# A change to a kernel

A Trainium2 kernel in raw Bass. Each change is traced through the code before it is run; then its result is given, and at the end why.

## The inputs

From the reference program:

~~~python
D_MODEL = 1024
BATCH = 1
SEQ = 512
DEPTH = 1
CHUNK = 64
EPS = 1e-6
ATT_HEADS = 16
ATT_KV_HEADS = 2
HEAD_DIM = 64
ATT_GROUP = ATT_HEADS // ATT_KV_HEADS
ATT_WIDTH = ATT_HEADS * HEAD_DIM
KV_WIDTH = ATT_KV_HEADS * HEAD_DIM
WINDOW = 128
WINDOW_CHUNKS = WINDOW // CHUNK
KEY_BLOCK = (WINDOW_CHUNKS + 1) * CHUNK
ROPE_DIM = HEAD_DIM // 4
ROPE_THETA = 500000.0
SG_BLOCK = 128
SG_GROUPS = 8
SG_WIDTH = 1024
SG_GROUP_WIDTH = SG_WIDTH // SG_GROUPS
N_BRANCHES = 2
IN_SIZES = [ATT_WIDTH, KV_WIDTH, KV_WIDTH, ATT_WIDTH,
            SG_WIDTH, SG_WIDTH, SG_WIDTH,
            N_BRANCHES * D_MODEL]
IN_WIDTH = int(sum(IN_SIZES))
IN_SPLITS = [int(s) for s in np.cumsum(IN_SIZES)[:-1]]
N_META = 16
D_MIX = D_MODEL
D_POOL = D_MIX // 4
POOL_WINDOWS = (2, 4, 8, 16)
POOL_GROUPS = len(POOL_WINDOWS)
POOL_GW = D_POOL // POOL_GROUPS
D_CONV = D_MIX // 4
CONV_K = 31
D_RNN = D_MIX - D_POOL - D_CONV
RG_HEADS = 8
RG_HD = D_RNN // RG_HEADS
RG_CONV_K = 4
RG_C = 8.0
def setup_inputs(seed=0):
    out = dict(first_inputs(seed))
    for name, value in second_inputs(seed + 1).items():
        if name != "x":
            out[name + "_2"] = value
    return out
def setup_inputs(seed=0):
    import zlib
    import numpy as np
    out = dict(_drawn_inputs(seed))
    spreads = {}
    factors = {'b_merge': 23.925,
     'att_sinks': 48.332,
     'sg_ln_g': 8.0,
     'sg_ln_b': 40.453,
     'convb_dw_b_2': 5.869,
     'convb_ln_g_2': 3.67,
     'convb_ln_b_2': 8.0,
     'rg_b_a_2': 62.499,
     'rg_b_x_2': 42.084,
     'sg_b': 3.02}
    for name, (base, spread) in spreads.items():
        noise = np.random.default_rng([zlib.crc32(name.encode()), seed]).standard_normal(out[name].shape)
        drawn = base * np.exp(spread * noise) if base else spread * noise
        out[name] = __import__('jax').numpy.asarray(drawn.astype(out[name].dtype))
    for name, factor in factors.items():
        out[name] = (out[name] * factor).astype(out[name].dtype)
    return out
~~~

## The kernel

This version passes the check below. Parts that the changes do not touch are left out, as marked.

~~~python
import concourse.bass as bass
from concourse import mybir
from contextlib import ExitStack
F32 = mybir.dt.float32
R32 = mybir.dt.float32r
ALU = mybir.AluOpType
ACT = mybir.ActivationFunctionType
AX = mybir.AxisListType
D = 1024
S = 512
NM = 16
SM = S + NM
EPS = 1e-6
KT = D // 128
class Queues:
    def __init__(self, sems):
        self.sems = sems
        self.count = {k: 0 for k in sems}
        self.items = {k: [] for k in sems}
        self.items["sp"] = []
        self.seen = {k: {} for k in self.items}
    def wait(self, eng, *events):
        for ev in events:
            if ev is None:
                continue
            sem, v = ev
            if self.seen[eng].get(sem.name, 0) >= v:
                continue
            self.seen[eng][sem.name] = v
            self.items[eng].append(lambda e, sem=sem, v=v: e.wait_ge(sem, v))
    def op(self, eng, fn, *events, signal=True):
        self.wait(eng, *events)
        if not signal:
            self.items[eng].append(fn)
            return None
        self.count[eng] += 1
        sem = self.sems[eng]
        self.items[eng].append(lambda e: fn(e).then_inc(sem, 1))
        return (sem, self.count[eng])
    def dma(self, eng, out, in_, sem, *events):
        s, box = sem
        self.wait(eng, *events)
        box[0] += 16
        self.items[eng].append(lambda e: e.dma_start(out, in_).then_inc(s, 16))
        return (s, box[0])
def build(nc, t):
    with ExitStack() as ctx:
        def sb(name, shape, dt=F32):
            return ctx.enter_context(nc.sbuf_tensor(name, shape, dt))
        def new_sem(name):
            return ctx.enter_context(nc.semaphore(name))
        def dsem(name):
            return (new_sem(name), [0])
        q = Queues({k: new_sem("s_" + k) for k in ("pe", "act", "dve", "pool")})
        T = lambda fn, *w, **k: q.op("pe", fn, *w, **k)
        A = lambda fn, *w, **k: q.op("act", fn, *w, **k)
        V = lambda fn, *w, **k: q.op("dve", fn, *w, **k)
        G = lambda fn, *w, **k: q.op("pool", fn, *w, **k)
        Fm = sb("Fm", [128, 4, 4224])
        Ah = sb("Ah", [128, 4224], R32)
        Al = sb("Al", [128, 4224], R32)
        Hh = sb("Hh", [128, 8, 512], R32)
        Hl = sb("Hl", [128, 8, 512], R32)
        M = sb("M", [128, 5120], R32)
        NRAW, NW = 2, 3
# ... lines 66 to 68 left out
        P = sb("P", [128, 2048])
        ident = sb("ident", [128, 128])
# ... lines 71 to 73 left out
        NT = 7
        tmp = sb("tmp", [128, NT, SM])
        metaT = sb("metaT", [128, 8, 16])
        vec = sb("vec", [128, 160])
        sm = sb("sm", [128, 224])
        ps = ctx.enter_context(nc.psum_tensor("ps", [128, 8, 512], F32))
        F1, F2, F3, F4 = (Fm[:, i, 0:4096].rearrange("p (k n) -> p k n", k=8) for i in range(4))
        A8h = Ah[:, 0:4096].rearrange("p (k n) -> p k n", k=8)
        A8l = Al[:, 0:4096].rearrange("p (k n) -> p k n", k=8)
        AMh = Ah[:, :].rearrange("p (k n) -> p k n", k=8)
        AMl = Al[:, :].rearrange("p (k n) -> p k n", k=8)
        def f(ap):
            return ap.bitcast(F32)
# ... lines 87 to 99 left out
        sinkb = sm[:, 0:16]
        def load(dst, src, name):
            return q.dma("sp", dst, src, dsem(name))
        bank_free = [None] * 8
# ... lines 104 to 147 left out
        def cols(nm, r0, c0, n, kk=8, per=2):
            for c in range(n):
                tiles.extend((len(blocks), i, per) for i in range(per))
                blocks.append((nm, r0, c0 + 1024 // kk * per * c, kk, per))
# ... lines 152 to 179 left out
        def raw_block(b):
            _, _, _, kk, per = blocks[b]
            return raw[:, b % NRAW].rearrange("p k n -> p (k n)")[:, 0:1024 * per].rearrange("p (k n) -> p k n", k=kk)
        def load_block():
            b = fed[0]
            nm, r0, c0, kk, per = blocks[b]
            src = t[nm][0][r0:r0 + 128 * kk, c0:c0 + 1024 // kk * per].rearrange("(k p) n -> p k n", p=128)
            used = raw_used[b - NRAW] if b >= NRAW else None
            raw_ev.append(q.dma("sp", raw_block(b), src, d_raw[b % NRAW], used))
            fed[0] += 1
        def feed(upto):
            while fed[1] < min(upto, len(tiles)):
                j = fed[1]
                b, i, per = tiles[j]
                while fed[0] < min(b + NRAW, len(blocks)) and fed[0] - NRAW < len(raw_used):
                    load_block()
                s, kk = j % NW, blocks[b][3]
                n = 1024 // kk
                src = raw_block(b)[:, :, i * n:i * n + n]
                used = w_used[j - NW] if j >= NW else None
                eh = A(lambda e, s=s, src=src, kk=kk: e.activation(wtile(whi, s, kk), src, ACT.Copy), raw_ev[b], used)
                hi_ev.append(eh)
                lo_ev.append(G(lambda e, s=s, src=src, kk=kk: e.tensor_tensor(
                    wtile(wlo, s, kk), src, f(wtile(whi, s, kk)), ALU.subtract), eh))
                if i == per - 1:
                    raw_used.append(lo_ev[-1])
                fed[1] += 1
        def wtile(w, s, kk):
            return w[:, s].rearrange("p k n -> p (k n)").rearrange("p (k n) -> p k n", k=kk)
        at = [0]
        bgs, late = [], []
        def tick():
            for g in list(bgs):
                if next(g, bgs) is bgs:
                    bgs.remove(g)
        def start(g):
            if next(g, bgs) is not bgs:
                bgs.append(g)
        def ended(g):
            while True:
                try:
                    next(g)
                except StopIteration as end:
                    return end.value
        def late_tick():
            for g in list(late):
                if next(g, late) is late:
                    late.remove(g)
        def finish(g):
            for _ in g:
                pass
            for gs in (bgs, late):
                if g in gs:
                    gs.remove(g)
        def product(groups, xh, xl, kev, ks=range(8), kk=8, first=True, last=True):
            j = at[0]
            at[0] += 1
# ... lines 237 to 242 left out
            evs = []
            for g, banks in enumerate(groups):
                if first:
                    q.wait("pe", *[bank_free[bk] for bk, _, _ in banks])
                for n, (k, w, x) in enumerate(order):
                    q.wait("pe", *kev[k])
                    if w is wlo:
                        q.wait("pe", lo_ev[j])
                    for i, (bk, c0, c1) in enumerate(banks):
                        def mm(e, w=w, x=x, bk=bk, c0=c0, c1=c1, k=k, g=g,
                               st=(first and n == 0), sp=(last and n == len(order) - 1)):
                            wt = wtile(w, s, kk)[:, k % kk, 128 * g:128 * g + 128]
                            return e.matmul(ps[:, bk, 0:c1 - c0], wt, x[:, k, c0:c1], start=st, stop=sp)
                        ev = T(mm, signal=(n == len(order) - 1 and i == len(banks) - 1))
                evs.append(ev)
            w_used.append(ev)
# ... lines 259 to 261 left out
        def one_bank(n=3):
            b = rot[0] % n
            rot[0] += 1
            return b
        def two_banks():
            b = 2 * (rot[0] % 2)
            rot[0] += 1
            return b
        tmp_free = {i: None for i in range(NT)}
        def new_tmp():
            s = next(iter(tmp_free))
            return s, tmp_free.pop(s)
        def release(s, ev):
            tmp_free[s] = ev
        e_x = []
# ... lines 277 to 281 left out
        e_rope = load(rope, t["c_rope"], "d_rope")
        e_sink = load(sinkb, sink_src.broadcast_to([128, 16]), "d_sink")
        em = T(lambda e: e.transpose(ps[:, 3, 0:8], rows[0][0:8], ident[0:8, 0:8]), e_gr, e_id)
        e_gn = V(lambda e: e.tensor_copy(g_n, ps[:, 3, 0:8]), em)
        bank_free[3] = e_gn
        hev = []
        for k in range(8):
            bk = 4 + k % 4
            for i in range(4):
                ev = T(lambda e, k=k, i=i, bk=bk: e.transpose(ps[:, bk, 128 * i:128 * i + 128],
                                                             xn[:, i, 128 * k:128 * k + 128], ident[:]),
                       e_x[k // 4], e_id, bank_free[bk], signal=(i == 3))
            eh = A(lambda e, k=k, bk=bk: e.activation(Hh[:, k], ps[:, bk, :], ACT.Copy, scale=g_n[:, k:k + 1]), ev,
                   e_gn)
            el = V(lambda e, k=k, bk=bk: e.scalar_tensor_tensor(Hl[:, k], ps[:, bk, :], g_n[:, k:k + 1],
                                                               f(Hh[:, k]), ALU.mult, ALU.subtract), eh)
            bank_free[bk] = el
            hev.append([el])
        feed(2)
        scr = P[:, 1024:2048]
        ss = sm[:, 16:20]
        e_ss = []
        for i in range(4):
            e_ss.append(A(lambda e, i=i: e.activation(scr, xn[:, i, :], ACT.Square, accum_out=ss[:, i:i + 1]), e_x[1],
                          *e_ss[-1:]))
        rr = sm[:, 20:24]
        e1 = V(lambda e: e.tensor_scalar(rr, ss, 1.0 / D, EPS, ALU.mult, ALU.add), e_ss[-1])
        e2 = V(lambda e: e.reciprocal(rr, rr), e1)
        e_r = A(lambda e: e.activation(rr, rr, ACT.Sqrt), e2)
        def spread(dst, r, bank, e_rr):
            s, fr = new_tmp()
            d4 = tmp[:, s, 0:512].rearrange("p (i n) -> p i n", i=4)
            idb = ident[:].rearrange("p (o n) -> p o n", o=1).broadcast_to([128, 4, 128])
            rb = r.rearrange("p (i o) -> p i o", o=1).broadcast_to([128, 4, 128])
            ed = V(lambda e: e.tensor_tensor(d4, idb, rb, ALU.mult), e_rr, e_id, fr)
            yield
            em = T(lambda e: e.matmul(ps[:, bank, :], ones[:], tmp[:, s, 0:512], start=True, stop=True), ed, e_ones,
                   bank_free[bank])
            release(s, em)
            if dst is None:
                return em
            ec = V(lambda e: e.tensor_copy(dst, ps[:, bank, :]), em)
            bank_free[bank] = ec
            return ec
        def scaled(out, bk, R, e_mm, *w):
            ev = V(lambda e: e.tensor_tensor(out, ps[:, bk, :], R, ALU.mult), e_mm, *w)
            bank_free[bk] = ev
            return ev
        def single(xh, xl, kev, ks=range(8), nb=4):
            bk = one_bank(nb)
            return bk, product([[(bk, 0, 512)]], xh, xl, kev, ks)[0]
        def h_product(nb=4):
            return single(Hh, Hl, hev, nb=nb)
        RB = Rb[:, 0:512]
        kdh = M[:, 0:1024].rearrange("p (g n) -> p g n", g=2)
        kdl = M[:, 1024:2048].rearrange("p (g n) -> p g n", g=2)
        vv = M[:, 2048:3072].rearrange("p (t g n) -> p t g n", t=4, g=2)
        pth = M[:, 3072:4096].rearrange("p (k n) -> p k n", k=2)
        ptl = M[:, 4096:5120].rearrange("p (k n) -> p k n", k=2)
        def split(dh, dl, src, *w):
            ea = A(lambda e: e.activation(dh, src, ACT.Copy), *w)
            return V(lambda e: e.tensor_tensor(dl, src, f(dh), ALU.subtract), ea)
        ropes = [0]
        def rotate(bk, em, done):
            s, fr = new_tmp()
            e0 = scaled(tmp[:, s, 0:512], bk, RB, em, e_Rb, fr)
            yield
            pb = 4 + ropes[0] % 4
            ropes[0] += 1
            ep = T(lambda e: e.matmul(ps[:, pb, :], perm, tmp[:, s, 0:512], start=True, stop=True),
                   e0, e_perm, bank_free[pb])
            s2, fr = new_tmp()
            ea = V(lambda e: e.tensor_tensor(tmp[:, s2, 0:512], ps[:, pb, :], rope[:, 1, :], ALU.mult),
                   ep, e_rope, fr)
            bank_free[pb] = ea
            eb = V(lambda e: e.tensor_tensor(tmp[:, s, 0:512], tmp[:, s, 0:512], rope[:, 0, :], ALU.mult), ep)
            ec = V(lambda e: e.tensor_tensor(tmp[:, s, 0:512], tmp[:, s, 0:512], tmp[:, s2, 0:512], ALU.add), ea, eb)
            release(s2, ec)
            done(s, ec)
        k_ev = []
        def k_done(s, er):
            bgs.append(k_split(s, er))
        def k_split(s, er):
            for g in range(2):
                o, x = 64 * g, 64 - 64 * g
                ea = V(lambda e, g=g, o=o: e.tensor_copy(kdh[o:o + 64, g], tmp[o:o + 64, s, 0:512]), er)
                eb = V(lambda e, g=g, o=o: e.tensor_tensor(kdl[o:o + 64, g], tmp[o:o + 64, s, 0:512],
                                                           f(kdh[o:o + 64, g]), ALU.subtract), ea)
                if g == 1:
                    release(s, eb)
                ec = V(lambda e, g=g, o=o, x=x: e.tensor_copy(kdh[x:x + 64, g], f(kdh[o:o + 64, g])), ea)
                ed = V(lambda e, g=g, o=o, x=x: e.tensor_copy(kdl[x:x + 64, g], f(kdl[o:o + 64, g])), eb)
                k_ev.extend([ec, ed])
                yield
        q_ev = {}
        qs = (A8h, A8l)
        def q_done(k):
            def done(s, er):
                q_ev[k] = []
                for b in range(2):
                    o, x, y = 64 * b, 64 - 64 * b, qs[b]
                    ea = A(lambda e, y=y, o=o: e.activation(y[o:o + 64, k], tmp[o:o + 64, s, 0:512], ACT.Copy), er)
                    q_ev[k].append(V(lambda e, y=y, o=o, x=x: e.tensor_tensor(
                        y[x:x + 64, k], tmp[o:o + 64, s, 0:512], f(y[o:o + 64, k]), ALU.subtract), ea))
                release(s, q_ev[k][1])
            return done
        got = {}
        def v_turn(bk, em):
            s, fr = new_tmp()
            e0 = scaled(tmp[:, s, 0:512], bk, RB, em, e_Rb, fr)
            yield
            for i in range(4):
                ev = T(lambda e, i=i: e.transpose(ps[:, 6, 128 * i:128 * i + 128], tmp[:, s, 128 * i:128 * i + 128],
                                                  ident[:]), e0, bank_free[6], signal=(i == 3))
            release(s, ev)
            pv = ps[:, 6, :].rearrange("p (t g n) -> p t g n", t=4, g=2)
            ea = V(lambda e: e.tensor_copy(vv[:, :, :, 0:64], pv), ev)
            got["v"] = V(lambda e: e.tensor_tensor(vv[:, :, :, 64:128], pv, f(vv[:, :, :, 0:64]), ALU.subtract), ea)
            bank_free[6] = got["v"]
        def meta_steps():
            mss = sm[0:16, 24:25]
            e0 = A(lambda e: e.activation(P[0:16, 1024:2048], mt, ACT.Square, accum_out=mss), vs_["meta"])
            e1 = V(lambda e: e.tensor_scalar(mss, mss, 1.0 / D, EPS, ALU.mult, ALU.add), e0)
            e2 = V(lambda e: e.reciprocal(mss, mss), e1)
            e3 = A(lambda e: e.activation(mss, mss, ACT.Sqrt), e2)
            md = sm[0:16, 26:42]
            e4 = V(lambda e: e.tensor_scalar(md, ident[0:16, 0:16], mss, None, ALU.mult), e3)
            yield
            for k in range(8):
                T(lambda e, k=k: e.transpose(ps[:, 7, 16 * k:16 * k + 16], mt[:, 128 * k:128 * k + 128],
                                             ident[0:16, 0:16]), vs_["meta"], bank_free[7], signal=False)
            e5 = T(lambda e: e.matmul(ps[:, 7, 128:144], ones[0:16, :], md, start=True, stop=True), e4)
            V(lambda e: e.tensor_copy(metaT[:].rearrange("p k n -> p (k n)"), ps[:, 7, 0:128]), e5)
            rm = sm[:, 42:58]
            got["meta"] = V(lambda e: e.tensor_copy(rm, ps[:, 7, 128:144]), e5)
            bank_free[7] = got["meta"]
        def first_factors():
            nonlocal e_Rb
            yield
            e_Rb = yield from spread(RB, rr, 3, e_r)
        e_Rb = None
        start(first_factors())
        b1, m1 = h_product(3)
        b2, m2 = h_product(3)
        b3, m3 = h_product(3)
        start(rotate(b1, m1, k_done))
        start(v_turn(b2, m2))
        start(rotate(b3, m3, q_done(0)))
        start(vector_rows())
        for k in range(1, 8):
            bk, em = h_product(3)
            start(rotate(bk, em, q_done(k)))
            if k == 6:
                start(meta_steps())
        za_ev = []
        for k in range(8):
            bk, em = h_product(3)
            s, fr = new_tmp()
            e0 = scaled(tmp[:, s, 0:512], bk, RB, em, fr)
            e1 = A(lambda e, s=s, k=k: e.activation(F2[:, k], tmp[:, s, 0:512], ACT.Silu), e0)
            release(s, e1)
            za_ev.append(e1)
        e_v = got["v"]
        e_metaT = got["meta"]
        e_vec = got["vec"]
        def before(evs, what, i):
            return evs[(what, i)] if i >= 0 else None
        Pf = P[:].rearrange("p (u h n) -> p u h n", u=2, h=4)
        s_b = ps[:, 4:6, :].rearrange("p b n -> p (b n)").rearrange("p (h n) -> p h n", h=4)
        p_free = [None, None]
        st = {}
        reach = lambda p: ((0, 0, 64), (64, 0, 128)) if p == 0 else ((0, 0, 192), (64, 64, 256))
        e_p0 = V(lambda e: e.memset(P[:], 0.0), got["meta"], e_ss[-1])
        def at_small(i):
            c = 64 + 24 * (i % 2)
            return [sm[:, c + 4 * n:c + 4 * n + 4] for n in range(5)]
        def at_scores(i):
            p, j = i // 4, i % 4
            g = j // 2
            W = 128 if p == 0 else 256
            k0 = 0 if p == 0 else (p - 1) * 128
            for e2 in range(2):
                for b in range(2):
                    out = ps[:, 4 + b, 256 * e2:256 * e2 + W]
                    lhs = qs[b][:, 2 * j + e2, 128 * p:128 * p + 128]
                    ready = (bank_free[4], bank_free[5], *q_ev[2 * j + e2], *k_ev)
                    T(lambda e, out=out, lhs=lhs: e.matmul(out, lhs, kdh[:, g, k0:k0 + W], start=True, stop=False),
                      *ready, signal=False)
                    ev = T(lambda e, out=out, lhs=lhs: e.matmul(
                        out, lhs, kdl[:, g, k0:k0 + W], start=False, stop=True), signal=(e2 == 1 and b == 1))
            mx, ng, es, _, _ = at_small(i)
            sk = sinkb[:, 4 * j:4 * j + 4].rearrange("p (e b) -> p b e", b=2)
            v4 = lambda a: a.rearrange("p (b e) -> p b e", b=2)
            for o, c0, c1 in reach(p):
                e1 = V(lambda e, o=o, c0=c0, c1=c1: e.tensor_reduce(mx[o:o + 64], s_b[o:o + 64, :, c0:c1], AX.X,
                                                                   ALU.max), ev, before(st, "den", i - 2))
            e2_ = V(lambda e: e.scalar_tensor_tensor(v4(mx), v4(mx), 0.125, sk, ALU.mult, ALU.max), e1, e_sink)
            V(lambda e: e.tensor_scalar(ng, mx, -1.0, None, ALU.mult), e2_)
            st[("m", i)] = V(lambda e: e.tensor_tensor(v4(es), sk, v4(mx), ALU.subtract), e2_)
        def at_exp(i):
            p, u = i // 4, i % 2
            _, ng, es, rs, _ = at_small(i)
            e0 = e_p0
            if i in (4, 5):
                e0 = V(lambda e: e.memset(Pf[64:128, u, :, 0:64], 0.0), p_free[u])
            for h in range(4):
                for o, c0, c1 in reach(p):
                    e5 = A(lambda e, h=h, o=o, c0=c0, c1=c1: e.activation(
                        Pf[o:o + 64, u, h, c0:c1], s_b[o:o + 64, h, c0:c1], ACT.Exp, bias=ng[o:o + 64, h:h + 1],
                        scale=0.125, accum_out=rs[o:o + 64, h:h + 1]), st[("m", i)], e0,
                        p_free[u])
            bank_free[4] = bank_free[5] = e5
            st[("e", i)] = A(lambda e: e.activation(es, es, ACT.Exp))
        def at_norm(i):
            u, W = i % 2, 128 if i < 4 else 256
            _, _, es, rs, rd = at_small(i)
            e7 = V(lambda e: e.tensor_tensor(rd, rs, es, ALU.add), st[("e", i)])
            e8 = V(lambda e: e.reciprocal(rd, rd), e7)
            rb = rd.rearrange("p (h o) -> p h o", o=1).broadcast_to([128, 4, W])
            st[("p", i)] = G(lambda e: e.tensor_tensor(Pf[:, u, :, 0:W], Pf[:, u, :, 0:W], rb, ALU.mult), e8)
            st[("den", i)] = st[("p", i)]
        def at_turn(i):
            p, u = i // 4, i % 2
            nk = 1 if p == 0 else 2
            for k in range(nk):
                for h in range(4):
                    ev = T(lambda e, k=k, h=h: e.transpose(ps[:, 6 + k, 128 * h:128 * h + 128],
                                                           Pf[:, u, h, 128 * k:128 * k + 128], ident[:]),
                           st[("p", i)], bank_free[6 + k], signal=(k == nk - 1 and h == 3))
            p_free[u] = ev
            ea = A(lambda e: e.activation(pth[:, 0:nk], ps[:, 6:6 + nk, :], ACT.Copy), ev, before(st, "pv", i - 1))
            eb = V(lambda e: e.tensor_tensor(ptl[:, 0:nk], ps[:, 6:6 + nk, :], f(pth[:, 0:nk]), ALU.subtract), ea)
            bank_free[6] = bank_free[7] = eb
            st[("pt", i)] = eb
        def at_pv(i):
            p, j = i // 4, i % 4
            g = j // 2
            nk = 1 if p == 0 else 2
            n = 0
            for k in range(nk):
                kt = p if p == 0 else p - 1 + k
                for b in (pth, ptl):
                    n += 1
                    ev = T(lambda e, b=b, k=k, kt=kt, n=n: e.matmul(ps[:, 3, :], vv[:, kt, g, :], b[:, k, :],
                                                                    start=(n == 1), stop=(n == 2 * nk)),
                           st[("pt", i)], e_v, bank_free[3], signal=(n == 2 * nk))
            st[("pv", i)] = ev
            s, fr = new_tmp()
            o2 = tmp[0:64, s, 0:512]
            ea = A(lambda e: e.activation(o2, ps[64:128, 3, :], ACT.Copy), ev, fr)
            half_sum = []
            for b in range(2):
                x = slice(256 * b, 256 * b + 256)
                half_sum.append(V(lambda e, b=b, x=x: e.tensor_tensor(
                    tmp[64 * b:64 * b + 64, s, x], ps[0:64, 3, x], tmp[0:64, s, x], ALU.add), ea))
            bank_free[3] = half_sum[1]
            for b in range(2):
                src = tmp[64 * b:64 * b + 64, s, 256 * b:256 * b + 256].rearrange("p (e n) -> p e n", e=2)
                dst = F2[64 * b:64 * b + 64, 2 * j:2 * j + 2, 128 * p:128 * p + 128]
                ev = V(lambda e, src=src, dst=dst: e.tensor_tensor(dst, src, dst, ALU.mult), half_sum[b],
                       za_ev[2 * j], za_ev[2 * j + 1])
            release(s, ev)
            st[("o", i)] = ev
        def attention():
            for i in range(19):
                if 1 <= i < 17:
                    at_norm(i - 1)
                if i < 16:
                    at_scores(i)
                if i >= 3:
                    at_pv(i - 3)
                if 2 <= i < 18:
                    at_turn(i - 2)
                if i < 16:
                    at_exp(i)
                yield
        at_g = attention()
        start(at_g)
        vs_ev, u_ev, zs_ev = [], [], []
        for dst, evs in ((F3, vs_ev), (F4, u_ev)):
            for k in range(8):
                bk, em = h_product(3)
                evs.append(scaled(dst[:, k], bk, RB, em, *q_ev[7], e_vec))
        aev = []
        for k in range(8):
            bk, em = h_product(3)
            if k == 1:
                finish(at_g)
            if k >= 2:
                for i in ([0, 1], [2, 3], [4], [5], [6], [7])[k - 2]:
                    aev.append([split(A8h[:, i], A8l[:, i], F2[:, i], st[("o", 15)], st[("pv", 15)])])
            zs_ev.append(scaled(F1[:, k], bk, RB, em, hev[7][0]))
            for buf, evs in ((F3, vs_ev), (F4, u_ev)):
                evs[k] = A(lambda e, k=k, buf=buf: e.activation(buf[:, k], buf[:, k], ACT.Gelu), evs[k])
        zu_ev = []
        for k in range(8):
            e1 = A(lambda e, k=k: e.activation(F1[:, k], F1[:, k], ACT.Silu), zs_ev[k])
            zu_ev.append(V(lambda e, k=k: e.tensor_tensor(F4[:, k], F4[:, k], F1[:, k], ALU.mult), e1, u_ev[k]))
        F2f = F2.rearrange("p k n -> p (k n)")
        gbc, bbc, bsb, wraw = (F2f[:, 1024 * i:1024 * i + 1024] for i in range(4))
        wsem = dsem("d_sg")
        row = lambda ap: ap.rearrange("(a n) -> a n", a=1).broadcast_to([128, 1024])
        q.dma("sp", wraw.rearrange("p (g j) -> p g j", g=8), t["sg_w"][0].rearrange("g i j -> i g j"), wsem, aev[7][0])
        q.dma("sp", gbc, row(t["sg_ln_g"][0]), wsem)
        q.dma("sp", bbc, row(t["sg_ln_b"][0]), wsem)
        e_sgl = q.dma("sp", bsb, row(t["sg_b"][0].rearrange("g i -> (g i)")), wsem)
        wth = M[:, 0:1024]
        wtl = M[:, 1024:2048]
        vnh = M[:, 2048:3072]
        vnl = M[:, 3072:4096]
        def sg_weights():
            e0 = V(lambda e: e.memset(f(wth), 0.0), st[("pv", 15)])
            e1 = V(lambda e: e.memset(f(wtl), 0.0), e0)
            for g in range(8):
                ev = T(lambda e, g=g: e.transpose(ps[:, 6 + g // 4, 128 * (g % 4):128 * (g % 4) + 128],
                                                  wraw[:, 128 * g:128 * g + 128], ident[:]),
                       e_sgl, bank_free[6], bank_free[7], signal=(g == 7))
            w4 = ps[:, 6:8, :].rearrange("p b (g i) -> p (b g) i", i=128)
            h4 = wth.rearrange("p (g i) -> p g i", i=128)
            l4 = wtl.rearrange("p (g i) -> p g i", i=128)
            for p0, p1, c0 in ((0, 64, 0), (64, 128, 64)):
                ea = V(lambda e, p0=p0, p1=p1, c0=c0: e.tensor_copy(h4[p0:p1, :, c0:], w4[p0:p1, :, c0:]), ev, e1)
                eb = V(lambda e, p0=p0, p1=p1, c0=c0: e.tensor_tensor(l4[p0:p1, :, c0:], w4[p0:p1, :, c0:],
                                                                      f(h4[p0:p1, :, c0:]), ALU.subtract), ea)
            bank_free[6] = bank_free[7] = eb
            return eb
        sg = {}
        def sg_block(i):
            for k in range(8):
                ev = T(lambda e, k=k: e.transpose(ps[:, 4 + k // 4, 128 * (k % 4):128 * (k % 4) + 128],
                                                  F3[:, k, 128 * i:128 * i + 128], ident[:]),
                       vs_ev[k], bank_free[4], bank_free[5], signal=(k == 7))
            sg["turned"] = ev
            st6 = sm[:, 112:124].rearrange("p (a s) -> p a s", a=2)
            mv = sm[:, 124:126]
            vn = P[:, 0:1024]
            vb = ps[:, 4:6, :].rearrange("p b n -> p (b n)")
            V(lambda e: e.bn_stats(st6[:, 0], ps[:, 4, :]), ev)
            e1 = V(lambda e: e.bn_stats(st6[:, 1], ps[:, 5, :]))
            e2 = V(lambda e: e.bn_aggr(mv, sm[:, 112:124]), e1)
            e3 = V(lambda e: e.tensor_scalar(mv[:, 1:2], mv[:, 1:2], EPS, None, ALU.add), e2)
            e4 = V(lambda e: e.reciprocal(mv[:, 1:2], mv[:, 1:2]), e3)
            yield
            e5 = A(lambda e: e.activation(mv[:, 1:2], mv[:, 1:2], ACT.Sqrt), e4)
            e6 = V(lambda e: e.tensor_scalar(vn, vb, mv[:, 0:1], mv[:, 1:2], ALU.subtract, ALU.mult), e5,
                   before(sg, "n", i - 1), p_free[0], p_free[1])
            bank_free[4] = bank_free[5] = e6
            yield
            e7 = V(lambda e: e.tensor_tensor(vn, vn, gbc, ALU.mult), e6, e_sgl)
            e8 = V(lambda e: e.tensor_tensor(vn, vn, bbc, ALU.add), e7)
            yield
            sg[("n", i)] = split(vnh, vnl, vn, e8, before(sg, "m", i - 1))
            yield
            for g in range(8):
                c = slice(128 * g, 128 * g + 128)
                o = slice(128 * (g % 4), 128 * (g % 4) + 128)
                for n, (a, b) in enumerate(((vnh, wth), (vnh, wtl), (vnl, wth))):
                    ev = T(lambda e, a=a, b=b, c=c, o=o, g=g, n=n: e.matmul(ps[:, 6 + g // 4, o], a[:, c], b[:, c],
                                                                            start=(n == 0), stop=(n == 2)),
                           sg[("n", i)], sg["w"], bank_free[6], bank_free[7], signal=(g == 7 and n == 2))
            sg[("m", i)] = ev
            mixed = ps[:, 6:8, :].rearrange("p b n -> p (b n)")
            t1 = P[:, 1024:2048]
            e1 = V(lambda e: e.tensor_tensor(t1, mixed, bsb, ALU.add), ev, before(sg, "u", i - 1))
            bank_free[6] = bank_free[7] = e1
            u = F4[:, :, 128 * i:128 * i + 128]
            sg[("u", i)] = G(lambda e: e.tensor_tensor(u, u, t1.rearrange("p (g i) -> p g i", g=8), ALU.mult), e1,
                             zu_ev[7])
        def spatial():
            sg["w"] = sg_weights()
            yield
            for i in range(4):
                late.append(sg_block(i))
                yield
                yield
        sg_g = spatial()
        def gate(col, dst=None, *w):
            bk, em = h_product()
            s, fr = new_tmp()
            e0 = scaled(tmp[:, s, 0:512], bk, RB, em, fr)
            out = tmp[:, s, 0:512] if dst is None else dst
            e1 = A(lambda e, s=s, out=out: e.activation(out, tmp[:, s, 0:512], ACT.Sigmoid, bias=bm[:, col:col + 1]),
                   e0, e_vec, *w)
            if dst is not None:
                release(s, e1)
            return s, e1
        y_ev = []
        for n in range(0, 8, 2):
# ... lines 670 to 672 left out
            for m in range(2):
                bk, em = single(A8h, A8l, aev)
                s, e1 = gates[m]
                ev = scaled(F1[:, n + m], bk, tmp[:, s, 0:512], em, e1, zu_ev[n + m])
                release(s, ev)
                y_ev.append(ev)
        e_att = em
# ... lines 680 to 687 left out
        def small_weights():
            e0 = V(lambda e: e.memset(P[:, 0:1280], 0.0), sg[("u", 3)])
            sem = dsem("d_sw")
            for a, nm in enumerate(("rg_w_a_2", "rg_w_x_2")):
                for h in range(2):
                    src = t[nm][0].rearrange("(c h) i j -> h i c j", h=2)[h]
                    q.dma("sp", wab[64 * h:64 * h + 64, a, :, 64 * h:64 * h + 64], src, sem, e0)
            for h in range(2):
                src = t["pool_w_2"][0].rearrange("(c h) i j -> h i c j", h=2)[h]
                q.dma("sp", wpl[64 * h:64 * h + 64, :, 64 * h:64 * h + 64], src, sem)
            ev = q.dma("sp", wpw, t["convb_pw_w_2"][0].rearrange("(c p) n -> p c n", p=128), sem)
            for _ in range(3):
# ... lines 700 to 706 left out
        for n in range(8):
            _, e1 = gate(8 + n, F3[:, n], sg["turned"])
            gs_ev.append(e1)
            aev.append([split(A8h[:, n], A8l[:, n], F4[:, n], sg[("u", 3)], e_att)])
        e_gs = w_used[-1]
        e_sw = got["sw"]
        xt_ev = []
        def x_again():
            for k in range(8):
                bk = 4 + k % 2
                for i in range(4):
                    ev = T(lambda e, k=k, i=i, bk=bk: e.transpose(ps[:, bk, 128 * i:128 * i + 128],
                                                                 xn2[:, i, 128 * k:128 * k + 128], ident[:]),
                           e_x2, bank_free[bk], signal=(i == 3))
                ec = A(lambda e, k=k, bk=bk: e.activation(F4[:, k], ps[:, bk, :], ACT.Copy), ev, aev[k][0])
                bank_free[bk] = ec
                xt_ev.append(ec)
                yield
        def decay():
            a = [sm[:, 150 + 4 * i:154 + 4 * i] for i in range(6)]
            e0 = V(lambda e: e.tensor_scalar(a[0], lam, -1.0, None, ALU.mult), e_vec)
            e1 = V(lambda e: e.tensor_tensor(a[1], lam, a[0], ALU.min), e0)
            e2 = A(lambda e: e.activation(a[1], a[1], ACT.Exp), e1)
            e3 = V(lambda e: e.tensor_scalar(a[2], a[1], 2.0, None, ALU.add), e2)
            e4 = V(lambda e: e.reciprocal(a[2], a[2]), e3)
            e5 = V(lambda e: e.tensor_tensor(a[1], a[1], a[2], ALU.mult), e4)
            e6 = V(lambda e: e.tensor_tensor(a[2], a[1], a[1], ALU.mult), e5)
            ev = V(lambda e: e.tensor_scalar(a[3], a[2], 1.0 / 17, 1.0 / 15, ALU.mult, ALU.add), e6)
            for d in (13, 11, 9, 7, 5, 3, 1):
                ev = V(lambda e: e.tensor_tensor(a[3], a[3], a[2], ALU.mult), ev)
                ev = V(lambda e, d=d: e.tensor_scalar(a[3], a[3], 1.0 / d, None, ALU.add), ev)
            ev = V(lambda e: e.tensor_tensor(a[3], a[3], a[1], ALU.mult), ev)
            e7 = V(lambda e: e.tensor_scalar(a[0], a[0], 0.0, None, ALU.max), e1)
            ev = V(lambda e: e.scalar_tensor_tensor(a[3], a[3], 2.0, a[0], ALU.mult, ALU.add), ev, e7)
            V(lambda e: e.tensor_scalar(a[4], a[3], -8.0, None, ALU.mult), ev)
            return a[4], a[5], V(lambda e: e.tensor_scalar(a[5], a[3], 8.0, None, ALU.mult), ev)
# ... lines 743 to 745 left out
        for n in range(8):
            bk, em = single(A8h, A8l, aev)
            s, fr = new_tmp()
            e0 = scaled(tmp[:, s, 0:512], bk, F3[:, n], em, gs_ev[n], fr)
# ... lines 750 to 758 left out
        e0 = V(lambda e: e.tensor_tensor(tm, metaT[:], mg, ALU.mult), e_metaT, e_vec, fr)
# ... lines 760 to 765 left out
        e_gf2 = V(lambda e: e.tensor_tensor(gf2, g_f, g_f, ALU.mult), e_vec)
        def square_sum(src, n, weighted, *w):
            dst = sq[n % 2] if n else sq[2]
            free = sq_free[n % 2] if n else acc_ev
# ... lines 770 to 808 left out
        def pair_product(b=None):
            b = two_banks() if b is None else b
            return b, product([[(b, 0, 264), (b + 1, 264, SM)]], AMh, AMl, u2ev)[0]
        half = lambda ap: ap.rearrange("p (b n) -> p b n", b=2)
        def pair_scaled(out, b, em, *w):
            src = ps[:, b:b + 2, 0:264]
            ev = V(lambda e: e.tensor_tensor(half(out), src, half(Rb[:]), ALU.mult), em, got["R2"], *w)
            bank_free[b] = bank_free[b + 1] = ev
            return ev
# ... lines 818 to 983 left out
        def rg_conv(c):
            e = A(lambda e: e.activation(xc[:, c], cxp[:, c, 0:SM], ACT.Identity, scale=rw[:, c, 0:1],
                                         bias=rc_b[:, c:c + 1]), cx_ev[c], e_f4)
            for k in range(1, 4):
                e = V(lambda e, k=k: e.scalar_tensor_tensor(xc[:, c], cxp[:, c, k:k + SM], rw[:, c, k:k + 1],
                                                            xc[:, c], ALU.mult, ALU.add), e)
            xc_ev.append(e)
# ... lines 991 to 1032 left out
        def rg_all():
            yield from rg_pair(0)
            yield from rg_pair(2)
        N_DVE = 22
        TAPS = (2, 2, 2, 3, 3, 3, 2, 1, 4)
# ... lines 1038 to 1042 left out
        def cx_done(c):
            b, em = made[c]
            cx_ev.append(pair_scaled(cxp[:, c, 3:531], b, em, z1, e_f1, e_f2))
            rg_conv(c)
# ... lines 1047 to 1069 left out
        def pool_product(c, b):
            b, em = pair_product(b)
            pl_ev.append(pair_scaled(pl[:, c], b, em))
            pool_g.append(pool_mix(c))
            late.insert(0, pool_g[c])
# ... lines 1075 to 1127 left out
        e_hout = w_used[-1]
        def factors(dst):
            v = sm[:, 146:150]
            e1 = V(lambda e: e.tensor_scalar(v, ss8[:, 0:4], 1.0 / D, EPS, ALU.mult, ALU.add), got["ss"])
            bank_free[7] = e1
            e2 = V(lambda e: e.reciprocal(v, v), e1)
            return A(lambda e: e.activation(dst, v, ACT.Sqrt), e2)
# ... lines 1135 to 1137 left out
        OT = F1.rearrange("p k n -> p (k n)").rearrange("p (t c) -> p t c", t=4)
        ot_ev = []
        def mlp_factors():
            for m in range(8):
                g = square_sum(F3[:, m], m, False, hm_ev[m], hs_ev[3])
                if m < 7:
                    ended(g)
                else:
                    yield from g
                if m == 3:
                    yield
            got["R3"] = yield from spread(RB, R3, 6, factors(R3))
# ... lines 1150 to 1164 left out
        for part in range(4):
# ... lines 1166 to 1168 left out
            for n in range(8):
                waiting.append(single(A8h, A8l, u3ev, nb=nb))
                while waiting and len(acts) < (min(8, 2 * (n - 2)) if part == 0 and n < 7 else n + 1):
                    bk, em = waiting.pop(0)
                    i = len(acts)
# ... lines 1174 to 1206 left out
        def _(e):
            for fn in q.items["sp"]:
                fn(e)
        @block.scalar
        def _(e):
            for fn in q.items["act"]:
                fn(e)
        @block.vector
        def _(e):
            for fn in q.items["dve"]:
                fn(e)
        @block.gpsimd
        def _(e):
            for fn in q.items["pool"]:
                fn(e)
        @block.tensor
        def _(e):
            for fn in q.items["pe"]:
                fn(e)
_INS = ["x", "norm_g", "w_in", "b_merge", "att_sinks", "sg_w", "sg_b", "sg_ln_g", "sg_ln_b", "w_att_out", "w_sg_out",
# ... lines 1227 to 1248 left out
def kernel(**inputs):
# ... lines 1250 to 1257 left out
    for name, a in named.items():
        a = _np.ascontiguousarray(a)
        arrays[f"in_{name}"] = a
        t[name] = nc.dram_tensor(f"in_{name}", a.shape, _mybir.dt.from_np(a.dtype), kind="ExternalInput").ap()
    t["out"] = nc.dram_tensor("out_0", (1, S, D), _mybir.dt.float32, kind="ExternalOutput").ap()
# ... lines 1263 to 1266 left out
~~~

## The check

Each version is built for the chip and then run in the instruction-level simulator with its race detector on. The run must end, and the outputs must be finite and agree with the reference within bounds. A version can fail by a data race, a semaphore race, a deadlock, NaN or inf, wrong values, a read of memory that it has not written, or a refusal by the build. The simulator fills memory that was never written with NaN and refuses most reads of bytes that still belong to an earlier tile.

## Change 1, to the kernel above

~~~diff
--- before.py
+++ after.py
@@ -374,15 +374,19 @@
                 k_ev.extend([ec, ed])
                 yield
         q_ev = {}
-        qs = (A8h, A8l)
+        qs = (Ah[:, 0:4096], Al[:, 0:4096])
+        def q_at(b):
+            return qs[b].rearrange("p (j n e c) -> p j n e c", j=4, n=8, e=2)
         def q_done(k):
+            j, e2 = k // 2, k % 2
             def done(s, er):
                 q_ev[k] = []
                 for b in range(2):
-                    o, x, y = 64 * b, 64 - 64 * b, qs[b]
-                    ea = A(lambda e, y=y, o=o: e.activation(y[o:o + 64, k], tmp[o:o + 64, s, 0:512], ACT.Copy), er)
-                    q_ev[k].append(V(lambda e, y=y, o=o, x=x: e.tensor_tensor(
-                        y[x:x + 64, k], tmp[o:o + 64, s, 0:512], f(y[o:o + 64, k]), ALU.subtract), ea))
+                    o, x, y = 64 * b, 64 - 64 * b, q_at(b)[:, j, :, e2]
+                    src = tmp[o:o + 64, s, 0:512].rearrange("p (n c) -> p n c", n=8)
+                    ea = A(lambda e, y=y, o=o, src=src: e.activation(y[o:o + 64], src, ACT.Copy), er)
+                    q_ev[k].append(V(lambda e, y=y, o=o, x=x, src=src: e.tensor_tensor(
+                        y[x:x + 64], src, f(y[o:o + 64]), ALU.subtract), ea))
                 release(s, q_ev[k][1])
             return done
         got = {}
@@ -446,67 +450,76 @@
         e_vec = got["vec"]
         def before(evs, what, i):
             return evs[(what, i)] if i >= 0 else None
-        Pf = P[:].rearrange("p (u h n) -> p u h n", u=2, h=4)
-        s_b = ps[:, 4:6, :].rearrange("p b n -> p (b n)").rearrange("p (h n) -> p h n", h=4)
+        Pf = P[:].rearrange("p (u b t n) -> p u b t n", u=2, b=2, t=2)
+        s_b = ps[:, 4:6, 0:384].rearrange("p b (t n) -> p b t n", t=2)
         p_free = [None, None]
         st = {}
-        reach = lambda p: ((0, 0, 64), (64, 0, 128)) if p == 0 else ((0, 0, 192), (64, 64, 256))
         e_p0 = V(lambda e: e.memset(P[:], 0.0), got["meta"], e_ss[-1])
+        sinks4 = sm[:, 64:80].rearrange("p (j b t) -> p j b t", j=4, b=2)
+        by_head = sinkb.rearrange("p (j e b o) -> p j e b o", j=4, e=2, b=2)
+        for o in range(2):
+            src = by_head[64 * o:64 * o + 64, :, o].broadcast_to([64, 4, 2, 2])
+            e_sk = V(lambda e, o=o, src=src: e.tensor_copy(sinks4[64 * o:64 * o + 64], src), e_sink)
+        def span_of(p, t):
+            return (0, 0, 64 + 64 * t) if p == 0 else (64 * t, 128 * (p - 1) + 64 * t, 192)
         def at_small(i):
-            c = 64 + 24 * (i % 2)
-            return [sm[:, c + 4 * n:c + 4 * n + 4] for n in range(5)]
+            c = 400 + 16 * (i % 2)
+            mx, m, es, den = [ps[:, 5, c + 4 * n:c + 4 * n + 4].rearrange("p (b t) -> p b t", b=2) for n in range(4)]
+            c = 80 + 12 * (i % 2)
+            ng, rs, rd = [sm[:, c + 4 * n:c + 4 * n + 4].rearrange("p (b t) -> p b t", b=2) for n in range(3)]
+            return mx, m, es, den, ng, rs, rd
         def at_scores(i):
             p, j = i // 4, i % 4
             g = j // 2
-            W = 128 if p == 0 else 256
-            k0 = 0 if p == 0 else (p - 1) * 128
-            for e2 in range(2):
-                for b in range(2):
-                    out = ps[:, 4 + b, 256 * e2:256 * e2 + W]
-                    lhs = qs[b][:, 2 * j + e2, 128 * p:128 * p + 128]
-                    ready = (bank_free[4], bank_free[5], *q_ev[2 * j + e2], *k_ev)
-                    T(lambda e, out=out, lhs=lhs: e.matmul(out, lhs, kdh[:, g, k0:k0 + W], start=True, stop=False),
-                      *ready, signal=False)
-                    ev = T(lambda e, out=out, lhs=lhs: e.matmul(
-                        out, lhs, kdl[:, g, k0:k0 + W], start=False, stop=True), signal=(e2 == 1 and b == 1))
-            mx, ng, es, _, _ = at_small(i)
-            sk = sinkb[:, 4 * j:4 * j + 4].rearrange("p (e b) -> p b e", b=2)
-            v4 = lambda a: a.rearrange("p (b e) -> p b e", b=2)
-            for o, c0, c1 in reach(p):
-                e1 = V(lambda e, o=o, c0=c0, c1=c1: e.tensor_reduce(mx[o:o + 64], s_b[o:o + 64, :, c0:c1], AX.X,
-                                                                   ALU.max), ev, before(st, "den", i - 2))
-            e2_ = V(lambda e: e.scalar_tensor_tensor(v4(mx), v4(mx), 0.125, sk, ALU.mult, ALU.max), e1, e_sink)
-            V(lambda e: e.tensor_scalar(ng, mx, -1.0, None, ALU.mult), e2_)
-            st[("m", i)] = V(lambda e: e.tensor_tensor(v4(es), sk, v4(mx), ALU.subtract), e2_)
+            for b in range(2):
+                for t in range(2):
+                    _, k0, W = span_of(p, t)
+                    out = ps[:, 4 + b, 192 * t:192 * t + W]
+                    c = 1024 * j + 128 * (2 * p + t)
+                    lhs = qs[b][:, c:c + 128]
+                    ready = (bank_free[4], bank_free[5], *q_ev[2 * j], *q_ev[2 * j + 1], *k_ev)
+                    T(lambda e, out=out, lhs=lhs, k0=k0, W=W: e.matmul(out, lhs, kdh[:, g, k0:k0 + W], start=True,
+                                                                       stop=False), *ready, signal=False)
+                    ev = T(lambda e, out=out, lhs=lhs, k0=k0, W=W: e.matmul(
+                        out, lhs, kdl[:, g, k0:k0 + W], start=False, stop=True), signal=(b == 1 and t == 1))
+            mx, m, es, _, ng, _, _ = at_small(i)
+            sk = sinks4[:, j]
+            if p == 0:
+                for t in range(2):
+                    e1 = V(lambda e, t=t: e.tensor_reduce(mx[:, :, t], s_b[:, :, t, 0:64 + 64 * t], AX.X, ALU.max), ev)
+            else:
+                e1 = V(lambda e: e.tensor_reduce(mx, s_b, AX.X, ALU.max), ev)
+            e2_ = V(lambda e: e.scalar_tensor_tensor(m, mx, 0.125, sk, ALU.mult, ALU.max), e1, e_sk)
+            V(lambda e: e.tensor_scalar(ng, m, -1.0, None, ALU.mult), e2_)
+            st[("m", i)] = V(lambda e: e.tensor_tensor(es, sk, m, ALU.subtract), e2_)
         def at_exp(i):
             p, u = i // 4, i % 2
-            _, ng, es, rs, _ = at_small(i)
+            _, _, es, _, ng, rs, _ = at_small(i)
             e0 = e_p0
             if i in (4, 5):
-                e0 = V(lambda e: e.memset(Pf[64:128, u, :, 0:64], 0.0), p_free[u])
-            for h in range(4):
-                for o, c0, c1 in reach(p):
-                    e5 = A(lambda e, h=h, o=o, c0=c0, c1=c1: e.activation(
-                        Pf[o:o + 64, u, h, c0:c1], s_b[o:o + 64, h, c0:c1], ACT.Exp, bias=ng[o:o + 64, h:h + 1],
-                        scale=0.125, accum_out=rs[o:o + 64, h:h + 1]), st[("m", i)], e0,
-                        p_free[u])
+                e0 = V(lambda e: e.memset(Pf[:, u, :, 1, 0:64], 0.0), p_free[u])
+            for b in range(2):
+                for t in range(2):
+                    c0, _, W = span_of(p, t)
+                    e5 = A(lambda e, b=b, t=t, c0=c0, W=W: e.activation(
+                        Pf[:, u, b, t, c0:c0 + W], s_b[:, b, t, 0:W], ACT.Exp, bias=ng[:, b, t:t + 1], scale=0.125,
+                        accum_out=rs[:, b, t:t + 1]), st[("m", i)], e0, p_free[u])
+            st[("e", i)] = A(lambda e: e.activation(es, es, ACT.Exp))
             bank_free[4] = bank_free[5] = e5
-            st[("e", i)] = A(lambda e: e.activation(es, es, ACT.Exp))
         def at_norm(i):
             u, W = i % 2, 128 if i < 4 else 256
-            _, _, es, rs, rd = at_small(i)
-            e7 = V(lambda e: e.tensor_tensor(rd, rs, es, ALU.add), st[("e", i)])
-            e8 = V(lambda e: e.reciprocal(rd, rd), e7)
-            rb = rd.rearrange("p (h o) -> p h o", o=1).broadcast_to([128, 4, W])
-            st[("p", i)] = G(lambda e: e.tensor_tensor(Pf[:, u, :, 0:W], Pf[:, u, :, 0:W], rb, ALU.mult), e8)
-            st[("den", i)] = st[("p", i)]
+            _, _, es, den, _, rs, rd = at_small(i)
+            e7 = V(lambda e: e.tensor_tensor(den, rs, es, ALU.add), st[("e", i)])
+            e8 = V(lambda e: e.reciprocal(rd, den), e7)
+            rb = rd.rearrange("p b (t o) -> p b t o", o=1).broadcast_to([128, 2, 2, W])
+            st[("p", i)] = G(lambda e: e.tensor_tensor(Pf[:, u, :, :, 0:W], Pf[:, u, :, :, 0:W], rb, ALU.mult), e8)
         def at_turn(i):
             p, u = i // 4, i % 2
             nk = 1 if p == 0 else 2
             for k in range(nk):
                 for h in range(4):
                     ev = T(lambda e, k=k, h=h: e.transpose(ps[:, 6 + k, 128 * h:128 * h + 128],
-                                                           Pf[:, u, h, 128 * k:128 * k + 128], ident[:]),
+                                                           Pf[:, u, h // 2, h % 2, 128 * k:128 * k + 128], ident[:]),
                            st[("p", i)], bank_free[6 + k], signal=(k == nk - 1 and h == 3))
             p_free[u] = ev
             ea = A(lambda e: e.activation(pth[:, 0:nk], ps[:, 6:6 + nk, :], ACT.Copy), ev, before(st, "pv", i - 1))
@@ -530,17 +543,18 @@
             o2 = tmp[0:64, s, 0:512]
             ea = A(lambda e: e.activation(o2, ps[64:128, 3, :], ACT.Copy), ev, fr)
             half_sum = []
-            for b in range(2):
+            for b in (1, 0):
                 x = slice(256 * b, 256 * b + 256)
                 half_sum.append(V(lambda e, b=b, x=x: e.tensor_tensor(
-                    tmp[64 * b:64 * b + 64, s, x], ps[0:64, 3, x], tmp[0:64, s, x], ALU.add), ea))
-            bank_free[3] = half_sum[1]
-            for b in range(2):
-                src = tmp[64 * b:64 * b + 64, s, 256 * b:256 * b + 256].rearrange("p (e n) -> p e n", e=2)
-                dst = F2[64 * b:64 * b + 64, 2 * j:2 * j + 2, 128 * p:128 * p + 128]
-                ev = V(lambda e, src=src, dst=dst: e.tensor_tensor(dst, src, dst, ALU.mult), half_sum[b],
+                    ps[64 * b:64 * b + 64, 3, x], ps[0:64, 3, x], tmp[0:64, s, x], ALU.add), ea))
+            release(s, half_sum[1])
+            for n, b in enumerate((1, 0)):
+                src = ps[64 * b:64 * b + 64, 3, 256 * b:256 * b + 256].rearrange("p (t e n) -> p t e n", t=2, e=2)
+                dst = F2[64 * b:64 * b + 64, 2 * j:2 * j + 2, 128 * p:128 * p + 128].rearrange(
+                    "p e (t n) -> p t e n", t=2)
+                ev = V(lambda e, src=src, dst=dst: e.tensor_tensor(dst, src, dst, ALU.mult), half_sum[n],
                        za_ev[2 * j], za_ev[2 * j + 1])
-            release(s, ev)
+            bank_free[3] = ev
             st[("o", i)] = ev
         def attention():
             for i in range(19):
~~~

### Trace

1. The diff in order.
 - `qs`, `q_at`, `q_done`: query columns in Ah/Al become (j, chunk n, e, c).
 - `Pf`, `s_b`, sinks: P is viewed as (u, b, t, n); scores take columns 0:384 of banks 4 and 5; `sinks4` is sm[:, 64:80].
 - `at_small`: mx, m, es, den go to bank 5, columns 400 to 431; ng, rs, rd go to sm 80 to 103.
 - `at_scores`, `at_exp`, `at_norm`, `at_turn`: loops over (b, t); the `den` wait is dropped; es Exp is traced before `bank_free` is set.
 - `at_pv`: the half sum is written back into bank 3; tmp is released sooner, the bank later.

2. Does the new query order reach the right scores? `q_at(b)[:, j, :, e2]` stores head 4j+2·e2+b at column 1024j+128n+64·e2+c. `c = 1024 * j + 128 * (2 * p + t)` takes chunk 2p+t with both e, so output row 64e+c is one query of head 4j+2e+b. For i=0: t=0 has keys 0:64 and t=1 keys 0:128. For i=6 (p=1, j=2): keys 0:192 and 64:256. For i=15 (p=3, j=3): c=3840 and 3968, keys 256:448 and 320:512. The last column is 4095, inside 4096. The window is three chunks, as `KEY_BLOCK` gives. Closed.

3. Who writes the query bytes? Each `q_done(k)` fills all eight chunks of its j, e2; `at_scores` waits on both `q_ev[2 * j]` and `q_ev[2 * j + 1]`. Both inputs of the subtract start at partition o, so there is no quadrant mismatch. Closed by `*q_ev[2 * j], *q_ev[2 * j + 1], *k_ev`.

4. Are the sinks per row right? `by_head[64 * o:64 * o + 64, :, o]` is [64, 4, 2, 1], broadcast over t; row half o receives sink 4j+2o+b, and half o is e=o. The copies wait `e_sink` and the reader waits `e_sk`, whose count covers the first copy. sm 64:80, 80:92 and 92:104 do not overlap one another.

5. Does P hold zeros where no Exp writes? For p=0, t=0 columns 64:128 stay zero from `e_p0`. At i=4 and 5, t=0 writes 0:192 and t=1 writes 64:256; the stale t=1 columns 0:64 are cleared by `e.memset(Pf[:, u, :, 1, 0:64], 0.0)` after `p_free[u]`. t=0 columns 192:256 are still zero from the start. Both u are covered.

6. Does the dropped `before(st, "den", i - 2)` open a hazard on small buffers? Take i=4 against i=2. ng(2) is read by ACT; DVE at_norm(2) waited `st[("e", 2)]` before at_scores(4) on the same queue, and that event follows the Exps. rs(2) is read by DVE before `st[("m", 4)]`, on which ACT waits. rd(2) is read by Pool; e8(4) waits es Exp(4), traced after Exps that waited p_free[0], the transpose event of block 2, which waited `st[("p", 2)]`. All bytes are ordered.

7. Operand legality. VectorE takes at most one PSUM tensor input by the Trainium skill's PSUM page. `tensor_tensor(es, sk, m)`, `tensor_tensor(den, rs, es)` and the `scalar_tensor_tensor` each pair one PSUM with one SBUF input. The Pool multiply uses only P and sm. Writes to PSUM are fp32. In at_pv, `ps[0:64, 3, x]` pairs with tmp, and src in PSUM pairs with F2 in SBUF. The operands have at most three free dims, as the old `vv` subtract has.

8. Does at_pv still give the same attention output? Transposes number h as (b, t), so columns are 256b+128t+64e+c. `"p (t e n) -> p t e n"` and the F2 view `"p e (t n) -> p t e n"` match that order. For b=1, rows 64:128 of columns 256:512 are overwritten after ACT copied them (`ea`). b=0 writes rows 0:64 of columns 0:256, which b=1 does not read. `half_sum[n]` follows the same (1, 0) order. `release(s, half_sum[1])` is the last tmp reader, and `bank_free[3] = ev` is the last bank access. Closed.

9. Does bank 5 remain exclusive now that it holds mx, m, es and den? The accesses to it in block i are: PE scores; DVE reduce, m, ng, es; ACT Exps of s_b; ACT Exp of es in place; DVE e7 writing den and e8 reading it. The release is `bank_free[4] = bank_free[5] = e5`. e5 is the fourth s_b Exp; the es Exp has the next ACT count. Tracing its line earlier does not move the released count. e7 and e8 come later still.

10. Run iteration i=1. at_norm(0) is traced first: DVE waits `st[("e", 0)]`, then writes den at bank 5 columns 412:416 and reads it. at_scores(1) follows: PE waits e5(0), q_ev and k_ev, writes bank 4 (b=0), then bank 5 columns 0:384 (b=1). None of those printed waits names e7(0), e8(0) or es(0). PE and DVE therefore meet in bank 5, partitions 0 to 127, without an order.

11. Could another PE wait cover it? at_turn(0) waits `st[("p", 0)]`, which follows e8(0), but it is traced at iteration 2, after scores(1). Scores(2) similarly lacks p(1). The product waits are traced before this tick: `bank_free` events of earlier `scaled` calls and `lo_ev` from Pool precede at_norm(i-1) on DVE. Lines of `product` are left out, so a weight wait might order es; it cannot cover e8, traced immediately before these scores.

12. Are the bytes disjoint, and does that help? Columns 412:416 and 0:384 do not overlap, and `start=True` clears bits but not data, so values survive by byte. The PSUM page says engines must be kept apart by bank × quadrant: a PE write with a VectorE access to disjoint columns still raises a collision, with dropped writes possible. The old version had these statistics in sm, so e5 was then the last access to bank 5. The moved storage lost that property.

13. Later users of bank 5: sg_block writes all 512 columns, but PE at_turn(15) has by then waited `st[("p", 15)]`, after e8(15). No byte race there.

14. Weighing: layout, windows, zeros, sinks, operands and byte lifetimes hold. The fault met first is at iteration 1 and recurs through i=15: PE scores in bank 5 against at_norm(i-1), with no ordering wait. The missing order is certain; whether the accesses coincide in time, and how strictly the detector judges disjoint columns, is less certain. The forecast is a race reported as a PSUM bank conflict.

Verdict before the run: it fails with a data race (chance of passing: 40 in 100).

### Result

The version failed with a data race.

~~~text
PsumBankConflict: PSUM bank conflict (core 0): PE WRITE(ps) and the earlier Activation WRITE(ps) both use PSUM bank 5, partitions 0-31, and nothing orders them: the earlier instruction is Activation instruction #64 and engine PE is only synchronized with Activation instructions through #63.
Prior Instruction I-400 : ACT Activation out=[dt.float32@ps_set+2968:[[4096, 128], [1, 4]]] in=[dt.float32@ps_set+2968:[[4096, 128], [1, 4]], 0, 1, 0] func=ActivationFunctionType.Exp  update:S[s_act]++1
Current Instruction I-3937 :  PE Matmult out=[dt.float32@ps_set+2560:[[4096, 128], [1, 64]]] in=[dt.float32r@M_set:[[5120, 128], [1, 64]], dt.float32r@Al_set+1024:[[4224, 128], [1, 128]]] start_tensor_calc=True stop_tensor_calc=False tile_size=(128, 128) tile_position=(0, 0) 
~~~

## Trying a fix

Trace steps 9 and 10 found this. Offset 2968 is bank 5 column 408, `es` of block 0; 2560 with `Al_set+1024` is the `b=1`, `t=0` score of block 1. Activation #64 is the `es` Exp, #63 is `e5`; `e7` and `e8` follow unreleased.

~~~diff
--- before.py
+++ after.py
@@ -512,4 +512,5 @@
             e7 = V(lambda e: e.tensor_tensor(den, rs, es, ALU.add), st[("e", i)])
             e8 = V(lambda e: e.reciprocal(rd, den), e7)
+            bank_free[5] = e8
             rb = rd.rearrange("p b (t o) -> p b t o", o=1).broadcast_to([128, 2, 2, W])
             st[("p", i)] = G(lambda e: e.tensor_tensor(Pf[:, u, :, :, 0:W], Pf[:, u, :, :, 0:W], rb, ALU.mult), e8)
~~~

`at_norm(i - 1)` is traced just before `at_scores(i)`, so PE now waits for `e8`, which follows the `es` Exp through `e7`. That orders every statistics access in bank 5 before the next scores; bank 4 keeps `e5`. No cycle appears: `e8` needs only work traced before those scores. The remaining risk is a second fault, in the bank 3 half sums or the four-dimensional views, that the first one hid. Chance of passing: 87 in 100.

The patched version passed the check.

The scores now wait for `e8`, the last access to bank 5 in a block, and the check reports no conflict; the version was not run on a chip. The patch cures the fault. It gives up an overlap: `ready` holds both banks' events before the first matmul, so the `b=0` scores in bank 4 also wait for `e8`, though bank 4 keeps `e5`. No other printed place needs the same mend.

## Why change 1 failed

Two engines that use one PSUM bank and quadrant need an order between them, even at disjoint columns; the message and the Trainium skill's PSUM page both give this rule. On a chip an overlap in time can raise a collision error, and a ScalarE write that collides with a TensorE write is mostly dropped. Before the change `es` and the denominators lay in `sm`, so `e5` was the last access to bank 5 in a block.

The trace in hindsight. One detail of step 10 is false: block 1 has p=0, so its b=1 scores write columns 0:64 and 192:320 of bank 5, not all of 0:384. The conclusion does not rest on it.

Steps 9 and 10 decided the case and, apart from that detail, hold: the `es` Exp has the next ACT count after `e5`, and no printed PE wait covers `es(0)`.

Step 14 puts forward `at_norm(i-1)`, while the reported pair is the `es` Exp of block 0 against the scores, already listed in step 10. The accesses `e7` and `e8` were unordered too by the printed code, but no message names them; the patched version orders them by `e8`.

Step 11 left open whether a weight wait in the left-out lines of `product` orders `es`; the result shows that none did for this pair. Step 14's doubt about disjoint columns is settled as well: the check goes by bank and partitions.

To carry over. When data moves into spare columns of a PSUM bank, check that the next access by another engine to the same quadrants of that bank is ordered, by the event that frees the bank or by another wait, after the last access to any column there, including in-place updates traced after the old release event.
